# A change to a kernel

A Trainium2 kernel in Tile. Each change is traced through the code before it is run; then its result is given, and at the end why.

## The inputs

From the reference program:

~~~python
D_MODEL = 1024
BATCH = 1
SEQ = 256
DEPTH = 1
GLA_HEADS = 4
GLA_DK = D_MODEL // 8
GLA_DV = D_MODEL // 4
GLA_GATE_RANK = 16
GLA_GATE_TAU = 16.0
GLA_CHUNK = 64
GDN_HEADS = 8
GDN_DK = D_MODEL // 8
GDN_DV = D_MODEL // 8
GDN_CONV = 5
GDN_CHUNK = 64
N_GROUPS = 4
EXPERTS_PER_GROUP = 8
N_EXPERTS = N_GROUPS * EXPERTS_PER_GROUP
TOP_K = 2
D_EXPERT = D_MODEL // 4
MOE_BLOCK = 128
EPS = 1e-6
GLA_QK = GLA_HEADS * GLA_DK
GLA_V = GLA_HEADS * GLA_DV
GDN_QK = GDN_HEADS * GDN_DK
GDN_V = GDN_HEADS * GDN_DV
IN_SPLITS = (
    GLA_QK, GLA_QK, GLA_V, GLA_V,
    GLA_GATE_RANK, GLA_GATE_RANK,
    GDN_QK, GDN_QK, GDN_V, GDN_V,
    4 * GDN_HEADS,
    D_MODEL, D_MODEL,
)
D_IN = sum(IN_SPLITS)
DEPTH_2 = 2
RET_HEADS = 4
RET_HEAD_DIM = D_MODEL // 2 // RET_HEADS
RET_VALUE_DIM = D_MODEL // 2 // RET_HEADS
RET_CHUNK = 128
RET_WIDTH = RET_HEADS * RET_VALUE_DIM
WIN_Q_HEADS = 8
WIN_KV_HEADS = 2
WIN_HEAD_DIM = D_MODEL // 2 // WIN_Q_HEADS
WINDOW = 128
LN_EPS = 1e-5
def setup_inputs(seed=0):
    out = dict(first_inputs(seed))
    for name, value in second_inputs(seed + 1).items():
        if name != "x":
            out[name + "_2"] = value
    return out
def setup_inputs(seed=0):
    import zlib
    import numpy as np
    out = dict(_drawn_inputs(seed))
    spreads = {}
    factors = {'gdn_norm_w': 3.006,
     'ret_gn_gain_2': 23.306,
     'sink_logit_2': 34.142,
     'router_coarse_b_2': 26.691,
     'router_fine_b_2': 7.804}
    for name, (base, spread) in spreads.items():
        noise = np.random.default_rng([zlib.crc32(name.encode()), seed]).standard_normal(out[name].shape)
        drawn = base * np.exp(spread * noise) if base else spread * noise
        out[name] = jnp.asarray(drawn.astype(out[name].dtype))
    for name, factor in factors.items():
        out[name] = (out[name] * factor).astype(out[name].dtype)
    return out
~~~

## The kernel

This version passes the check below. Parts that the changes do not touch are left out, as marked.

~~~python
import math
from contextlib import ExitStack
import numpy as np
import concourse.bass as bass
import concourse.tile as tile
from concourse import mybir
from concourse._compat import with_exitstack
F32 = mybir.dt.float32
F32R = mybir.dt.float32r
I32 = mybir.dt.int32
AF = mybir.ActivationFunctionType
ALU = mybir.AluOpType
# ... lines 13 to 16 left out
D = 1024
KT = 8
EPS = 1e-6
LN_EPS = 1e-5
GN_EPS = 1e-6
NEG = -1e30
ALPHA = (2.0 * 2) ** 0.25
DIN = 9280
SLOTS = 64
NE = 32
WT0 = 6
WE = 14
WF = 10
LASTK = [[slice(0, 4), slice(4, KT)], [slice(0, 4), slice(4, 6), slice(6, KT)]]
LASTC = [slice(k * 256, (k + 1) * 256) for k in range(4)]
WL = (0,0,0,0,0)
# ... lines 33 to 40 stand in the diff
ORDER = "kkggqgqgvBgJvg"
C_GQ, C_GK, C_GV, C_GR = 0, 512, 1024, 2048
C_LR = 3072
C_DQ, C_DK, C_DV, C_DZ = 3104, 4128, 5152, 6176
C_DAB = 7200
C_MA, C_MB = 7232, 8256
def _pack(c):
    off, cols = {}, 0
    for k, v in c.items():
        off[k] = (cols, v.shape[1])
        cols += v.shape[1]
    return np.concatenate([np.asarray(v, np.float32) for v in c.values()], axis=1), off
def _constants():
    s = np.arange(P)[:, None]
    t = np.arange(P)[None, :]
    return _pack({"ident": s == t, "before": s < t, "ones": np.ones((P, P)),
# ... lines 57 to 87 left out
def _fourier_rows(w):
# ... lines 89 to 91 left out
    rows.append(np.concatenate([256 * g + k for g in range(4)]))
# ... lines 93 to 102 left out
class Kern:
    def __init__(self, ctx, tc, a, dbg=None):
# ... lines 105 to 112 left out
        self.chain = None
# ... lines 114 to 126 left out
    def rtile(self, dt=F32):
        pool = self.ring.pop(0)
        self.ring.append(pool)
# ... lines 130 to 132 left out
    def pj(self):
        return self.psA.tile([P, 2, 512], F32, name="pj", tag="pj")
    def pb(self):
        return self.psA.tile([P, 512], F32, name="pb", tag="pb")
    def ps(self, which=None):
        if which is None:
            which = self.pi = 1 - self.pi
        return self.psB.tile([P, 512], F32, name="ps", tag=f"ps{which}")
    def mm(self, *a, **k):
        ins = self.nc.tensor.matmul(*a, **k)
        return self.tc.keep_in_program_order(ins) if self.pin else ins
    def tr(self, out, src):
        ins = self.nc.tensor.transpose(out, src, self.ident)
        return self.tc.keep_in_program_order(ins) if self.pin else ins
    def split(self, pool, src, shape, tag, out=None, engine=None):
# ... lines 148 to 154 stand in the diff
            return f()
        with ExitStack() as es:
            es.enter_context(self.tc.high_priority())
            if engine in self.chain:
                es.enter_context(self.tc.issue_after(self.chain[engine]))
            ins = f()
        self.chain[engine] = ins.ins
        return ins
    def wsplit(self, wt, kt, n=512, out=None, engine=None):
        with self.tc.high_priority():
            return self.split(self.whl, wt[:, kt, 0:n], [P, n], "w", out, engine)
    def proj_tm(self, wt, hh, hl, n=512, order=range(KT), out=None, fill=None, ahead=()):
        ps = None
        if out is None:
            ps = self.pj()
            out = [ps[:, 0], ps[:, 1]]
        order = list(order)
        for i, kt in enumerate(order):
            wh, wl = ahead[i] if i < len(ahead) else self.wsplit(wt, kt, n)
            if fill is not None:
                fill(i)
            for tt in range(2):
                lh, ll = hh[:, kt, tt * P:(tt + 1) * P], hl[:, kt, tt * P:(tt + 1) * P]
                self.mm(out[tt][:, :n], lh, wh, start=i == 0, stop=False)
                self.mm(out[tt][:, :n], lh, wl, start=False, stop=False)
                self.mm(out[tt][:, :n], ll, wh, start=False, stop=i == KT - 1)
        return ps
    def proj_cm(self, wt, hh, hl, fill=None):
        ps = self.pj()
        for kt in range(KT):
            wh, wl = self.wsplit(wt, kt)
            if fill is not None:
                fill(kt)
            for i in range(4):
                o = ps[:, i // 2, (i % 2) * T:(i % 2 + 1) * T]
                cs = slice(i * P, (i + 1) * P)
                self.mm(o, wh[:, cs], hh[:, kt, :], start=kt == 0 and i % 2 == 0, stop=False, skip_group_check=True)
# ... lines 192 to 209 stand in the diff
        w = w.rearrange("(k p) c -> p k c", k=KT) if kp else w.rearrange("(p k) c -> p k c", k=KT)
        self.queue("sp", lambda: self.nc.sync.dma_start(v[:, :, :n], w[:, :, c0:c0 + n]))
        return v
    def transpose_split(self, src, hh, hl, cols, n=KT, scale=None):
        nc = self.nc
        for b in range(n // 2):
            ps = self.ps()
            pv = ps.rearrange("p (k t) -> p k t", k=2)
            for j in range(2):
                for tt in range(2):
                    nc.tensor.transpose(pv[:, j, tt * P:(tt + 1) * P], src[:, tt, cols(2 * b + j)], self.ident)
            if scale is None:
                ks = slice(2 * b, 2 * b + 2)
                last = nc.scalar.activation(hh[:, ks, :], pv, AF.Copy)
                nc.vector.tensor_tensor(hl[:, ks, :], pv, hh[:, ks, :].bitcast(F32), op=ALU.subtract)
                continue
            for j in range(2):
                kt = 2 * b + j
                last = nc.scalar.activation(hh[:, kt, :], pv[:, j, :], AF.Copy, scale=scale[:, kt:kt + 1])
                nc.vector.scalar_tensor_tensor(hl[:, kt, :], pv[:, j, :], scale[:, kt:kt + 1],
                                               hh[:, kt, :].bitcast(F32), op0=ALU.mult, op1=ALU.subtract)
        return last
    def rsqrt(self, out, ss, scale, eps, name):
# ... lines 233 to 238 left out
        for _ in range(3):
# ... lines 240 to 256 left out
    def mixer1(self):
# ... lines 258 to 261 left out
        m1 = outer.enter_context(tc.tile_pool(reuse_waits="tile", name="m1", bufs=1))
# ... lines 263 to 277 left out
        for o, src, n in ((0, C_LR, 16), (32, C_LR + 16, 16), (64, C_DAB, 32)):
            nc.sync.dma_start(ws[:, :, o:o + n], wv[:, :, src:src + n])
# ... lines 280 to 295 left out
        def bcast(dst, src, n):
            nc.gpsimd.dma_start(dst, bass.AP(tensor=src.tensor, offset=src.offset, ap=[[0, P], [1, n]]))
# ... lines 298 to 310 left out
        hh = m1.tile([P, KT, T], F32R, name="hh")
        hl = m1.tile([P, KT, T], F32R, name="hl")
# ... lines 313 to 320 left out
        for _ in range(WARM):
# ... lines 322 to 325 left out
        for tt in range(2):
            nc.scalar.activation(xn[:, tt, :], x[:, tt, :], AF.Square, accum_out=ss[:, tt:tt + 1])
            self.rsqrt(r[:, tt:tt + 1], ss[:, tt:tt + 1], 1.0 / D, EPS, f"n1{tt}")
            last = nc.vector.tensor_scalar(xn[:, tt, :], x[:, tt, :], r[:, tt:tt + 1], None, op0=ALU.mult)
        with tc.issue_after(last.ins):
            wsh, wsl = self.split(pe, ws, [P, KT, 96], "ws")
        self.first = self.transpose_split(xn, hh, hl, lambda kt: slice(kt, D, KT), scale=n1)
        pl = self.ps()
        for kt in range(KT):
            self.mm(pl[0:96, :T], wsh[:, kt, :], hh[:, kt, :], start=kt == 0, stop=False)
            self.mm(pl[0:96, :T], wsl[:, kt, :], hh[:, kt, :], start=False, stop=False)
            self.mm(pl[0:96, :T], wsh[:, kt, :], hl[:, kt, :], start=False, stop=kt == KT - 1)
        nc.vector.tensor_scalar(lrT, pl[0:64, :T], c1("onerow")[0:64, :], None, op0=ALU.add)
        dabT = pe.tile([P, T], F32, name="dabT")
        nc.scalar.activation(dabT[64:96, :], pl[64:96, :T], AF.Copy)
        pd = self.ps()
        for tt in range(2):
            nc.tensor.transpose(pd[:, tt * 32:tt * 32 + 32], dabT[64:96, tt * P:(tt + 1) * P],
                                self.ident[64:96, 64:96])
        nc.vector.tensor_copy(dab.rearrange("p t c -> p (t c)"), pd[:, 0:64])
        psc = self.ps()
        nc.tensor.transpose(psc[:, :120], cw, self.ident[:120, :120])
        nc.vector.tensor_copy(cwT, psc[:, :120])
        es.close()
        self.dump("dab", dab)
        dT = [self.big(f"dT{u}", [P, 2, 4, P]) if u < 2 else dp.tile([P, 2, 4, P], F32, name=f"dT{u}") for u in range(4)]
        self.gla(w_in, hh, hl, lrT, w2b, dab, alog, dtb, gnw, oa, dT)
# ... lines 353 to 359 stand in the diff
            def parts(ps):
                def first():
                    self.queue("act", lambda: nc.scalar.activation(th, ps, AF.Tanh, scale=0.5))
                    if not second:
                        self.queue("dve", lambda: nc.vector.scalar_tensor_tensor(s, s, 1.0, ps, op0=ALU.add,
                                                                                 op1=ALU.mult))
                return [first]
            def rest():
                if not second:
                    if br == 1:
                        for tt in range(2):
                            sv = s[:, tt].rearrange("p (h d) -> p h d", h=4)
                            nc.gpsimd.tensor_tensor(sv, sv, gnw[:, None, 256:384].to_broadcast([P, 4, P]), op=ALU.mult)
                    return
                nc.vector.scalar_tensor_tensor(s, th, 1.0, s, op0=ALU.add, op1=ALU.mult)
# ... lines 375 to 381 stand in the diff
                gate(*gates.pop(0))
        self.gdn(gd, w_in, hh, hl, cwT, dT, ob, more)
        self.load_router(a["moe_w_group"][0], a["moe_w_router"][0], a["norm2_w"][0])
        cols = [("n2", a["norm2_w"][0], "(p k) -> p k", KT), ("nf", a["norm_f_w"], "(p k) -> p k", KT)]
        for l in range(2):
            for n in ("gain", "bias"):
                cols.append((f"1{l}" + n, a[f"ln1_{n}_2"][l], "(p k) -> p k", KT))
        for n in ("gain", "bias"):
            cols.append(("20" + n, a[f"ln2_{n}_2"][0], "(k p) -> p k", KT))
        cols.append(("gn", a["ret_gn_gain_2"][0], "(k p) -> p k", 4))
        for n, src, lay, k in cols:
            self.vec[n] = self.cp.tile([P, k], F32, name="v" + n)
            nc.gpsimd.dma_start(self.vec[n], src.rearrange(lay, k=k))
        self.vec["sink"] = self.cp.tile([P, 8], F32, name="vsink")
        bcast(self.vec["sink"], a["sink_logit_2"][0], 8)
        nc.gpsimd.tensor_scalar(self.vec["gn"], self.vec["gn"], 0.5, None, op0=ALU.mult)
# ... lines 398 to 402 left out
        def combine(c, tt):
            cs = slice(c * 512, (c + 1) * 512)
            for h in range(4 * c, 4 * c + 4):
                gs = slice(h * P, (h + 1) * P)
                self.queue("dve", lambda: nc.vector.scalar_tensor_tensor(
                    ob[:, tt, h, :], ob[:, tt, h, :], self.of[:, tt, h:h + 1], x[:, tt, gs], op0=ALU.mult, op1=ALU.mult))
            o = ob[:, tt, 4 * c:4 * c + 4].rearrange("p h d -> p (h d)")
            self.queue("dve", lambda: nc.vector.tensor_tensor(oa[:, tt, cs], oa[:, tt, cs], o, op=ALU.add))
        def turn(c):
            ps = self.pj().rearrange("p a (k t) -> p (a k) t", k=2)
            for k in range(4):
                for tt in range(2):
                    kt = 4 * c + k
                    self.tr(ps[:, k, tt * P:(tt + 1) * P], oa[:, tt, kt * P:(kt + 1) * P])
            def evacuate():
                ks = slice(4 * c, 4 * c + 4)
                self.queue("act", lambda: nc.scalar.activation(mh[c], ps, AF.Copy))
                self.queue("dve", lambda: nc.vector.tensor_tensor(ml[:, ks, :], ps, mh[c].bitcast(F32),
                                                                  op=ALU.subtract))
# ... lines 422 to 431 stand in the diff
        then = {(0, 0): lambda: ev.pop()(),
                (0, 1): lambda: (last(), rest(), combine(1, 0)),
                (1, 0): lambda: combine(1, 1),
                (1, 1): lambda: ev.append(turn(1)),
                (0, 2): lambda: ev.pop()()}
        class Mh:
            def __getitem__(self, k):
                return mh[k[1] // 4][k[0], k[1] % 4, k[2]]
        for c in range(2):
            for q in range(2):
                w = [self.wsplit(wts[c], 2 * q + j) for j in range(2)]
                then[c, q]()
                for tt in range(2):
                    self.out_products(ps[c][tt], Mh(), ml, w, q, tt, q == 0, False)
        ws = {}
        sh, sl = (m1.tile([P, 2, 2, 512], F32R, name="w" + t, tag=t) for t in ("hh", "hl"))
# ... lines 448 to 460 left out
        self.chain = None
# ... lines 462 to 467 left out
    def gla(self, w_in, hh, hl, lrT, w2b, dab, alog, dtb, gnw, oa, dT):
# ... lines 469 to 475 left out
        for d in range(2):
            l = g4.tile([P, 2, 512], F32, name=f"la{d}")
            s = g4.tile([P, 2, 512], F32, name=f"sp{d}")
            for tt in range(2):
# ... lines 480 to 483 left out
                nc.vector.scalar_tensor_tensor(s[:, tt, :], pz, 0.0, l[:, tt, :], op0=ALU.max, op1=ALU.subtract)
            la.append(l)
            sp.append(s)
# ... lines 487 to 496 left out
        for d in range(2):
            last = nc.scalar.activation(sp[d], sp[d], AF.Exp, scale=-1.0)
        nc.vector.tensor_scalar(w, u, 1.0, None, op0=ALU.add)
        with tc.issue_after(last.ins):
# ... lines 501 to 505 left out
        nc.vector.scalar_tensor_tensor(lg, z72[:, 64:72], 0.0, L72[:, 64:72], op0=ALU.min, op1=ALU.subtract)
# ... lines 507 to 511 left out
        nc.vector.scalar_tensor_tensor(lb, z[:, :, 16:32], 0.0, L[:, :, 16:32], op0=ALU.min, op1=ALU.subtract)
# ... lines 513 to 541 left out
        for d in range(2):
            nc.vector.tensor_tensor(la[d], la[d], sp[d], op=ALU.subtract)
# ... lines 544 to 547 left out
        for d in range(2):
# ... lines 549 to 562 left out
            ep.append(e1)
            en.append(e2)
            dec.append(dc)
# ... lines 566 to 575 left out
        ps = self.proj_cm(self.gq, hh, hl)
# ... lines 577 to 579 left out
        ps = self.proj_cm(self.load_w(w_in, C_GK), hh, hl)
# ... lines 581 to 584 left out
        for c in range(2):
            ps = self.proj_tm(self.load_w(w_in, C_GV + c * 512), hh, hl)
            nc.scalar.activation(v[:, :, c * 512:(c + 1) * 512], ps, AF.Copy)
        kk, psc = [], []
        for d in range(2):
# ... lines 590 to 597 left out
            psc.append(pS)
# ... lines 599 to 607 left out
            kk.append(la[d])
# ... lines 609 to 619 left out
        S = [{}, {}]
        prev = [None, None]
        for step in range(3):
            Sn = [g4.tile([P, 4, 256], F32, name=f"S{d}{step}", tag=f"S{d}{step}" if step else f"sp{d}")
                  for d in range(2)]
            for hp in range(2):
                pk = [self.ps(), self.ps()]
                for h in range(2):
                    hh_ = 2 * hp + h
                    for d in range(2):
                        c = step if d == 0 else 3 - step
# ... lines 631 to 634 left out
                for d in range(2):
                    c = step if d == 0 else 3 - step
                    if step == 0:
# ... lines 638 to 645 left out
            for d in range(2):
                c = step if d == 0 else 3 - step
# ... lines 648 to 651 left out
        for tt in range(2):
            for hp in range(2):
                po = self.ps()
                ops = []
                for h in range(2):
                    hh_ = 2 * hp + h
                    ops.append((slice(0, P), h, PT[:, tt * 4 + hh_, :], v[:, tt, hh_ * 256:(hh_ + 1) * 256]))
                    for d in range(2):
                        for hf in range(2):
                            c = 2 * tt + hf
                            if c in S[d]:
                                ops.append((slice(64 * hf, 64 * hf + 64), h, ep[d][:, hh_, c * 64:c * 64 + 64],
# ... lines 664 to 671 left out
                                         accum_out=ss[:, tt, hh_:hh_ + 1])
            self.rsqrt(rr[:, tt], ss[:, tt], 1.0 / 256, EPS, f"gla{tt}")
            for h in range(4):
                o = oa[:, tt, h * 256:(h + 1) * 256]
                nc.vector.scalar_tensor_tensor(o, o, rr[:, tt, h:h + 1], gnw[:, 0:256], op0=ALU.mult, op1=ALU.mult)
        es.close()
    def gdn(self, gd, w_in, hh, hl, cwT, dT, ob, more):
        nc, tc, sm, c1 = self.nc, self.tc, self.sm, self.c1
        ones = self.c("ones")
        qT = gd.tile([P, 8, T], F32, name="qT")
        kT = gd.tile([P, 8, T], F32, name="kT")
        ktok = gd.tile([P, 2, 8, P], F32, name="ktok")
        vtok = ob
        CT = gd.tile([P, 32, P], F32, name="CT")
        def conv(g, c, dst, rest):
# ... lines 687 to 694 stand in the diff
                            self.queue("act", lambda: nc.scalar.activation(dst[:, i, :], pv[:, i, :], AF.Copy, scale=wk))
                            continue
                        o = k - 2
                        t0, t1 = max(0, -o), min(T, T - o)
# ... lines 699 to 705 stand in the diff
            self.chunk(True, wt, hh, hl, parts, after)
        def inv_norm(src, name):
            sq = gd.tile([P, 4, T], F32, name="sq", tag="sq")
            nc.scalar.activation(sq, src, AF.Square)
            pss = self.ps()
            first = True
            for h in range(4):
                for tt in range(2):
                    self.mm(pss[:, tt * 4 + h:tt * 4 + h + 1], sq[:, h, tt * P:(tt + 1) * P], ones[:, 0:1],
                            start=first, stop=True, skip_group_check=True)
                    first = False
            r = sm.tile([P, 2, 4], F32, name=name)
            self.rsqrt(r.rearrange("p t h -> p (t h)"), pss[:, 0:8], 1.0, EPS, name)
            return r
        def bc4(ap):
# ... lines 721 to 750 left out
        def inverse():
# ... lines 752 to 765 left out
            for j in range(31, 0, -1):
# ... lines 767 to 770 left out
                nc.gpsimd.tensor_tensor(R[:, 0:j, j:32], R[:, 0:j, j:32], t, op=ALU.subtract)
            inv.update(R=R, Mt=Mt)
        def blocks():
            R, Mt = inv["R"], inv["Mt"]
            rD = self.dram.tile([2, 32, P, 32], F32, name="rD")
            self.queue("act", lambda: nc.scalar.activation(Mt, R.rearrange("p r c -> p c r"), AF.Copy))
            for k, s in enumerate((R, Mt)):
                self.queue("act", lambda: nc.scalar.dma_start(rD[k].rearrange("b (j r) c -> (b j) r c", j=4), s))
            ud = gd.tile([P, 32, 32], F32, name="UD", tag="M")
            td = gd.tile([P, 32, 32], F32, name="TD", tag="R")
            for d in range(2):
                bs = slice(16 * d, 16 * d + 16)
                for o, k in ((ud, d), (td, 1 - d)):
                    self.queue("sp", lambda: nc.sync.dma_start(o[:, bs, :], rD[k, bs].rearrange("b p c -> p b c")))
            inv.update(UD=ud, TD=td)
        rq = []
        def queries(hg, q4):
            rq.append(inv_norm(q4, f"rq{hg}"))
# ... lines 789 to 804 left out
        def joins():
# ... lines 806 to 861 left out
                pV3 = pV.rearrange("p (i t) -> p i t", i=8)
                for d in range(2):
                    f, s = (half[0], half[1]) if d == 0 else (half[1], half[0])
                    b = 16 * d + 8 * n
                    nc.vector.tensor_copy(CT[f, b:b + 8, s], pV3[f])
        def key_chunk(hg):
            kc = gd.tile([P, 4, T], F32, name="cch", tag="cch", bufs=2)
            conv(1, hg, kc, lambda: (keys(hg, kc), inverse() if hg else None))
        def query_chunk(hg):
            q4 = qT[:, 4 * hg:4 * hg + 4, :]
            conv(0, hg, q4, lambda: queries(hg, q4))
        def value_chunk(hg):
            vc = gd.tile([P, 4, T], F32, name="cch", tag="cch", bufs=2)
            conv(2, hg, vc, lambda: values(hg, vc))
        n = {"k": 0, "q": 0, "v": 0}
        for step in ORDER:
# ... lines 878 to 889 stand in the diff
        eG, neG, eT = self.eG, self.neG, self.eT
        def ps3():
            return self.ps().rearrange("p (i t) -> p i t", i=4)
        S, vn, vt, St = {}, {}, {}, {}
        for step in range(2):
            for hg in range(2):
                hs = slice(4 * hg, 4 * hg + 4)
                for d in range(2):
                    tt = step if d == 0 else 1 - step
                    u = 2 * hg + tt
                    ts = slice(tt * P, (tt + 1) * P)
                    r = vtok[:, tt, hs, :]
                    if step == 1:
                        pk = ps3()
                        for i in range(4):
                            self.mm(pk[:, i, :], kT[:, 4 * hg + i, ts], S[hg, d][:, i, :], start=i == 0, stop=True,
# ... lines 906 to 920 left out
                    if step == 0:
# ... lines 922 to 968 left out
    def load_router(self, wg, wr, gain, bias=None):
        nc, cp = self.nc, self.cp
        queue = nc.gpsimd if bias is None else nc.scalar
        rw = cp.tile([P, KT, 36], F32, name="rw", tag="rw")
        gk = cp.tile([P, KT], F32, name="rgk", tag="rgk")
        queue.dma_start(rw[:, :, 0:4], wg.rearrange("(k p) c -> p k c", k=KT))
        queue.dma_start(rw[:, :, 4:36], wr.rearrange("(k p) c -> p k c", k=KT))
        queue.dma_start(gk, gain.rearrange("(k p) -> p k", k=KT))
        self.rw = rw
        if bias is not None:
# ... lines 979 to 983 left out
            queue.dma_start(bk, lnb.rearrange("(k p) -> p k", k=KT))
            for ap, o, n in ((cb, 0, 4), (fb, 4, 32)):
                queue.dma_start(rb[:, o:o + n], bass.AP(tensor=ap.tensor, offset=ap.offset, ap=[[0, P], [1, n]]))
# ... lines 987 to 997 left out
    def moe(self, ep, w_gate, w_up, w_down, hd, name, scale, shift=None, rows=None, alpha=None, later=None,
            spill=NE // 2):
        nc, tc, x = self.nc, self.tc, self.x
        J = hd // P
# ... lines 1002 to 1007 left out
        xh = [self.big("xh", [P, D], F32R) for _ in range(2)]
# ... lines 1009 to 1012 left out
        rev, ones, before, iota64 = (self.c(n) for n in ("rev8", "ones", "before", "iota64"))
# ... lines 1014 to 1028 left out
        def turn(b, tt):
            pv = self.ps(1).rearrange("p (k t) -> p k t", k=4)
            for j in range(4):
                kt = 4 * b + j
                self.tr(pv[:, j, :], x[:, tt, kt * P:(kt + 1) * P])
            nc.vector.bn_stats(st[:, tt, b, :], x[:, tt, b * 512:(b + 1) * 512])
            h = ep.tile([P, 4, P], F32, name="xt", tag="hid", bufs=2)
            nc.scalar.activation(h, pv, AF.Copy)
            return h
        def logits(b, tt, h):
            if b == 0:
                pls.append(self.ps(0)[:, 0:36])
# ... lines 1041 to 1070 left out
        def normal(tt):
# ... lines 1072 to 1080 left out
            nc.gpsimd.tensor_tensor(xl[:, tt, :], n, xh[tt].bitcast(F32), op=ALU.subtract)
# ... lines 1082 to 1086 left out
        def gather(g):
            st = ST[g]
            o = mp.tile([P, KT, 4 * SLOTS], F32, name="xg", tag="xg")
            pv = [self.pb().rearrange("p (k s) -> p k s", k=2) for _ in range(4)]
            def passes(kts, srcs):
                for s, tt in srcs:
                    src = s[tt] if s is xh else s[:, tt]
                    for kt in kts:
                        self.mm(pv[kt // 2][:, kt % 2, :], src[:, kt:D:KT], st[:, tt].rearrange("p e s -> p (e s)"),
# ... lines 1096 to 1098 left out
            def rest():
# ... lines 1100 to 1115 left out
            return rest
# ... lines 1117 to 1121 left out
        with tc.high_priority():
            hs = [turn(0, tt) for tt in range(2)]
# ... lines 1124 to 1128 left out
        with tc.high_priority():
            h = turn(1, 0)
# ... lines 1131 to 1137 left out
        with tc.high_priority():
            h = turn(1, 1)
# ... lines 1140 to 1159 left out
        def load_pair(i):
# ... lines 1161 to 1164 left out
            last = i - NE // 2
            parts = lambda w: LASTK[w is w_up] if last == -1 else [slice(0, KT)]
            def down(vs):
                for cs in {-1: LASTC, -2: [slice(0, 512), slice(512, D)]}.get(last, [slice(0, D)]):
                    for e, v in zip(es, vs):
                        load(v[:, :, cs], w_down[e].rearrange(kv, k=J)[:, :, cs])
                return vs
            if hd == 256:
                out = []
                for e in es:
# ... lines 1175 to 1177 left out
                    out.append(v)
                v = self.rtile().rearrange("p (m k c) -> p m k c", m=2, k=J)
                return out, None, down([v[:, 0], v[:, 1]])
            out = []
            for w in (w_gate, w_up):
                vs = [self.rtile().rearrange("p (k c) -> p k c", k=KT) for _ in es]
                for ks in parts(w):
                    for e, v in zip(es, vs):
                        load(v[:, ks], w[e].rearrange(kv, k=KT)[:, ks])
                out.append(vs)
            return out + [down([self.rtile().rearrange("p (k c) -> p k c", k=J) for _ in es])]
# ... lines 1189 to 1198 left out
        def products(i, p, q):
            wgt, wup, _ = p["w"]
# ... lines 1201 to 1206 left out
            for po, kt, rhs in ops:
                for n in range(2):
                    c = 128 * u + 64 * n
                    last = self.mm(po[rows2[n]], xg[g][:, kt, c:c + 64], rhs(n), start=kt == 0, stop=kt == KT - 1,
                                   skip_group_check=True)
            return last
        def due(i):
# ... lines 1214 to 1221 left out
        def slots(i):
# ... lines 1223 to 1232 left out
            S = mp.tile([P, 2, P], F32R, name="S", tag="S", bufs=2)
# ... lines 1234 to 1238 left out
        def outputs(hT, wdn, wsl, yh, yl, cs):
            o = self.pb()[:, :cs.stop - cs.start]
            for j in range(J):
                for n in range(2):
                    self.mm(o[rows2[n]], hT[:, j, rows2[n]], wdn[n][:, j, cs], start=j == 0, stop=j == J - 1,
                            skip_group_check=True)
            act = nc.scalar.activation(yh[:, cs], o, AF.Copy, scale=wsl)
            pinned(nc.vector.scalar_tensor_tensor(yl[:, cs], o, wsl, yh[:, cs].bitcast(F32), op0=ALU.mult,
                                                  op1=ALU.subtract))
            return act
        def experts(i, p, fill):
# ... lines 1250 to 1255 left out
            fill(0)
            pt = self.ps(1)
            for j in range(J):
                last = self.tr(pt[:, j * P:(j + 1) * P], hid[:, j:hd:J])
            if i == NE // 2 - 1:
                self.warm(last, WT2)
            hT = mp.tile([P, J, P], F32, name="hT", tag="hT")
            nc.scalar.activation(hT.rearrange("p j s -> p (j s)"), pt[:, :J * P], AF.Copy)
            fill(1)
# ... lines 1265 to 1269 left out
            for c, cs in enumerate(halves):
                for tt in range(2):
                    pc = self.ps(1)
                    self.mm(pc, S[:, tt, :], yh[:, cs], start=True, stop=False)
                    last = self.mm(pc, S[:, tt, :], yl[:, cs], start=False, stop=True)
# ... lines 1275 to 1279 left out
                fill(2 + c)
                if i == NE // 2 - 1:
                    end_stats((c,))
            if i == NE // 2 - 1:
                self.warm(last, WE)
            return act
        def last_pair(i):
            def preload(c, bank):
                ts = [bank()[:, :256] for _ in range(2)]
# ... lines 1289 to 1303 left out
            for j in range(J):
                self.tr(pt[:, j * P:(j + 1) * P], hid[:, j:hd:J])
            hT = mp.tile([P, J, P], F32, name="hT", tag="hT")
            nc.scalar.activation(hT.rearrange("p j s -> p (j s)"), pt[:, :J * P], AF.Copy)
# ... lines 1308 to 1310 left out
            def add(c):
                cs = LASTC[c]
                far = c in px
                pc = px[c] if far else [self.ps(1)[:, :cs.stop - cs.start] for _ in range(2)]
# ... lines 1315 to 1331 left out
        def beyond():
            n = nc.values_load(cmi[0:1, 0:1], min_val=0, max_val=T)
            with tc.If(n > SLOTS):
# ... lines 1335 to 1337 left out
                for b in range(2):
                    pv = [self.pb().rearrange("p (k t) -> p k t", k=2) for _ in range(2)]
# ... lines 1340 to 1349 left out
                with tc.For_i(0, NE, 1) as e:
                    wc = mp.tile([P, 2, 1], F32, name="wc", tag="wc")
                    nc.vector.tensor_copy(wc, Wo[:, :, bass.ds(e, 1)])
                    ys = [[self.pb(), self.pb()] for _ in range(2)]
                    for j in range(J):
# ... lines 1355 to 1368 left out
                        for tt in range(2):
                            for hf_ in range(2):
                                self.mm(ys[tt][hf_], hv[:, tt * P:(tt + 1) * P], t3[:, hf_], start=j == 0,
                                        stop=j == J - 1)
# ... lines 1373 to 1384 left out
        with tc.issue_after(act.ins), tc.issue_after(dve.ins):
# ... lines 1386 to 1389 left out
            nc.vector.tensor_tensor(ge, lg[:, :, 0:4], bc(gm, 4), op=ALU.subtract)
            nc.vector.tensor_tensor(w2, m2, m1, op=ALU.subtract)
# ... lines 1392 to 1412 left out
            cm, cmi = tl("cm", [P, 1]), tl("cmi", [P, 1], I32)
            nc.vector.tensor_reduce(cm, pc[:, 0:32], axis=AX.X, op=ALU.max)
            nc.vector.tensor_copy(cmi, cm)
        if merged:
# ... lines 1417 to 1420 left out
            for i in range(NE // 2):
                nxt = {}
                def fill(q):
                    if q == 0 and i + 1 < NE // 2:
                        nxt.update(start(i + 1))
                        if due(i):
                            places(i // 2 + 1)
                            nxt["gather"] = gather(i // 2 + 1)
                            return
                    if not due(i):
                        qs = (q,)
                    elif q == 1:
                        nxt["gather"]()
                        return
                    else:
                        qs = (2 * q - 4, 2 * q - 3)
                    if nxt:
                        for k in qs:
                            products(i + 1, nxt, k)
                last = experts(i, p, fill)
                p = nxt
                if i == 2 and later is not None:
                    with tc.issue_after(last.ins):
                        later()
            self.pin = False
        else:
            for i in range(NE // 2 - 1):
# ... lines 1448 to 1452 left out
                for q in range(4):
                    last = products(i, p, q)
                if due(i):
                    places(i // 2 + 1)
                    with tc.issue_after(last.ins):
                        gather(i // 2 + 1)()
                last = experts(i, p, lambda q: None)
                if i == 2 and later is not None:
                    with tc.issue_after(last.ins):
                        later()
# ... lines 1463 to 1466 left out
    def keep_warm(self, n, ps=None):
        ps = self.ps() if ps is None else ps
        for _ in range(n):
            self.mm(ps[:, 0:P], self.ident, self.ident, start=True, stop=True, skip_group_check=True)
    def warm(self, after, n):
        ps = self.ps()
        with self.tc.issue_after(after.ins):
            for _ in range(n):
                self.mm(ps[:, 0:P], self.ident, self.ident, start=True, stop=True, skip_group_check=True)
    def open_moe(self, l):
# ... lines 1477 to 1479 left out
        if l == 0:
            self.steps = self.moe(ep, a["moe_w_gate"][0], a["moe_w_up"][0], a["moe_w_down"][0], 256, "1",
                                  scale=self.vec["n2"], later=lambda: self.load_router2(0))
        else:
            sc, sh = self.vec[f"1{l - 1}gain"], self.vec[f"1{l - 1}bias"]
            self.steps = self.moe(ep, *(a[f"expert_w_{n}_2"][l - 1] for n in ("gate", "up", "down")), 512, str(1 + l),
                                  scale=sc, shift=sh, rows=self.rows, alpha=ALPHA,
                                  later=lambda: self.load_router2(l), spill=NE // 4)
        next(self.steps)
    def rest_of_moe(self, mp):
        try:
            self.steps.send(mp)
        except StopIteration as e:
            return e.value
    def moe1(self):
        nc, tc, a, x = self.nc, self.tc, self.a, self.x
        with ExitStack() as es:
# ... lines 1497 to 1499 left out
            for _ in range(4):
                next(self.steps)
# ... lines 1502 to 1514 left out
    def row_bcast(self, b, src):
        nc = self.nc
        nc.gpsimd.dma_start(b[0:1, :], bass.AP(tensor=src.tensor, offset=src.offset, ap=[[D, 1], [1, D]]))
        nc.gpsimd.partition_broadcast(b, b[0:1, :])
        return b
    def ln_rows(self, which, l):
        return [self.row_bcast(self.big("ln" + n, [P, D]) if which == 2 else
                               self.cp.tile([P, D], F32, name="ln" + n, tag="ln" + n),
                               self.a[f"ln{which}_{n}_2"][l]) for n in ("gain", "bias")]
# ... lines 1524 to 1528 left out
    def residual_out(self, w, hh, hl, order, l, after):
        x = self.x
        wts = [self.load_w(w, c * 512, kp=True) for c in range(2)]
        lo = self.rtile(F32R).rearrange("p (k c) -> p k c", k=KT)
        step = lambda: next(self.steps)
# ... lines 1534 to 1539 left out
        self.chain = after
        ps = self.proj_tm(wts[0], hh, hl, order=order)
# ... lines 1542 to 1544 left out
        ps = self.pj()
        qs = [q // 2 for q in order[::2]]
        ws = {}
        for i, q in enumerate(qs):
            t = "w" + "hl"[i % 2]
            ws[q] = [self.wsplit(wts[1], 2 * q + j, out=(self.whl.tile([P, 512], F32R, name=t, tag=t), lo[:, 2 * i + j, :]))
                     for j in range(2)]
        self.chain = None
        for tt in range(2):
            for i, q in enumerate(qs):
                self.out_products(ps[:, tt], hh, hl, ws[q], q, tt, q == qs[0], q == qs[-1])
                if (tt, i) in ((0, 1), (0, 3), (1, 0), (1, 1)):
                    step()
# ... lines 1558 to 1564 left out
    def out_products(self, out, hh, hl, w, q, tt, first, last):
        for j, (wh, wl) in enumerate(w):
            lh, ll = hh[:, 2 * q + j, tt * P:(tt + 1) * P], hl[:, 2 * q + j, tt * P:(tt + 1) * P]
            self.mm(out, lh, wh, start=first and j == 0, stop=False)
            self.mm(out, lh, wl, start=False, stop=False)
            self.mm(out, ll, wh, start=False, stop=last and j == 1)
    def mixer2(self):
# ... lines 1572 to 1574 left out
        keep = es.enter_context(tc.tile_pool(reuse_waits="tile", name="mx2h", bufs=1))
# ... lines 1576 to 1595 left out
        hh = keep.tile([P, KT, T], F32R, name="hh")
        hl = keep.tile([P, KT, T], F32R, name="hl")
        wt = self.load_w(w_in, 2048)
        ahead = [self.wsplit(wt, kt, engine=nc.gpsimd) for kt in range(4)]
        self.transpose_split(x, hh, hl, lambda kt: slice(kt, D, KT), scale=self.vec["nf"])
# ... lines 1601 to 1605 left out
        def rope(out, src, j, q, dd, cos, sin):
            v = src.rearrange("p t (j q w d) -> p t j q w d", j=j, q=q, w=2)
# ... lines 1608 to 1610 left out
            for tt in range(2):
# ... lines 1612 to 1615 left out
                nc.vector.tensor_tensor(o1, o1, t[:, tt], op=ALU.subtract)
# ... lines 1617 to 1619 left out
        def to_channels(src, dst, n):
            for g in range(0, n, 2):
                pt = self.ps()
                m = min(2, n - g)
                for i in range(m):
                    for tt in range(2):
                        nc.tensor.transpose(pt[:, i * T + tt * P:i * T + (tt + 1) * P],
                                            src[:, tt, (g + i) * P:(g + i + 1) * P], self.ident)
                nc.scalar.activation(dst[:, g:g + m, :], pt[:, :m * T].rearrange("p (i t) -> p i t", i=m), AF.Copy)
        ps = self.proj_tm(wt, hh, hl, ahead=ahead)
        rope(rt, ps, 2, 4, 32, cos64, sin64)
        to_channels(rt, qbT, 4)
        ps = self.proj_tm(self.load_w(w_in, 2560, 256), hh, hl, 256)
# ... lines 1633 to 1639 left out
        def window(tt):
            po = self.ps()
            for pp in range(2):
# ... lines 1643 to 1657 left out
                nc.vector.tensor_tensor(m, skv[:, pp], m, op=ALU.subtract)
# ... lines 1659 to 1688 left out
        for i, dst in enumerate((qaT, kaT)):
            rt = mp.tile([P, 2, 512], F32, name="rt", tag="rt")
            ps = self.proj_tm(self.load_w(w_in, i * 512), hh, hl)
            rope(rt, ps, 1, 4, 64, cos128, sin128)
            to_channels(rt, dst, 4)
        ps = self.proj_tm(self.load_w(w_in, 1024), hh, hl)
        nc.scalar.activation(va, ps, AF.Copy)
        PT = []
        for hp in range(2):
# ... lines 1698 to 1705 left out
            for i in range(2):
# ... lines 1707 to 1713 left out
                PT.append(dm[:, i])
# ... lines 1715 to 1718 left out
        for tt in range(2):
# ... lines 1720 to 1728 left out
            for h in range(4):
                nc.vector.tensor_scalar(ya[:, tt, h * P:(h + 1) * P], py[:, h * P:(h + 1) * P],
                                        mv[:, tt, h, 0:1], rs[:, tt, h:h + 1], op0=ALU.subtract, op1=ALU.mult)
        ps = self.proj_tm(self.load_w(w_in, 1536), hh, hl)
# ... lines 1733 to 1737 left out
        ch = keep.tile([P, KT, T], F32R, name="ch", tag="hh")
        cl = keep.tile([P, KT, T], F32R, name="cl", tag="hl")
# ... lines 1740 to 1744 left out
    def mixer3(self):
# ... lines 1746 to 1748 left out
        keep = es.enter_context(tc.tile_pool(reuse_waits="tile", name="mx3h", bufs=1))
# ... lines 1750 to 1772 left out
        after = {"act": act.ins, "dve": dve.ins}
        xc = [self.big("xc", [P, 4, 256]) for _ in range(2)]
# ... lines 1775 to 1787 left out
        p128 = [self.ps(1) for _ in range(2)]
        yh = keep.tile([P, 2, 4, T], F32R, name="yTh")
        yl = keep.tile([P, 2, 4, T], F32R, name="yTl", tag="xT")
        for b in range(2):
# ... lines 1792 to 1805 left out
            nc.vector.tensor_tensor(y[:, 0, gs, :], pa, bs[:, gs, :], op=ALU.subtract)
# ... lines 1807 to 1809 left out
            nc.vector.tensor_tensor(yl[:, :, gs, :], y[:, :, gs, :], yh[:, :, gs, :].bitcast(F32), op=ALU.subtract)
# ... lines 1811 to 1814 left out
    def moe2(self, l):
        nc, tc, a, x = self.nc, self.tc, self.a, self.x
        with ExitStack() as es:
# ... lines 1818 to 1831 left out
            for c, cs in ((0, slice(0, 512)), (2, LASTC[2]), (3, LASTC[3])):
                v = px.get(c, [x[:, tt, cs] for tt in range(2)])
                nc.vector.tensor_scalar(x[:, 0, cs], v[0], mu[:, 0:1], r[:, 0:1], op0=ALU.subtract, op1=ALU.mult)
                nc.scalar.activation(x[:, 1, cs], v[1], AF.Identity, scale=r[:, 1:2], bias=nmr)
    def finish(self, mu, r, nmr, px):
# ... lines 1837 to 1845 left out
        for tt, cs in ((0, slice(0, 512)), (0, half), (1, slice(0, 512))):
            v = x[:, tt, cs]
            for w, s, g in [(v, v, gain[:, cs])] if cs != half else [(x[:, tt, LASTC[c]], px[c][tt], gain[:, LASTC[c]])
                                                                     for c in (2, 3)]:
                nc.vector.scalar_tensor_tensor(w, s, mu[:, tt:tt + 1], g, op0=ALU.subtract, op1=ALU.mult)
# ... lines 1851 to 1853 left out
    def ln_affine(self):
        for c in range(2):
            cs = slice(c * 512, (c + 1) * 512)
            for row, op in zip(self.rows, (ALU.mult, ALU.add)):
# ... lines 1858 to 1863 left out
    def ring_more(self, n=1):
# ... lines 1865 to 1867 left out
        es.callback(lambda: [self.ring.remove(pool) for _ in range(n)])
        return es
    def const_pool(self, src):
        es = ExitStack()
        pool = es.enter_context(self.tc.tile_pool(reuse_waits="tile", name="cst23", bufs=1))
        self.c2 = pool.tile(list(src.shape), F32, name="c2")
        self.nc.gpsimd.dma_start(self.c2, src)
# ... lines 1875 to 1895 left out
def kernel(**inputs):
# ... lines 1897 to 1901 left out
    given["w_fourier"] = _fourier_rows(given.pop("w_out_fourier_2")[0])
# ... lines 1903 to 1911 left out
~~~

## The check

Each version is built for the chip and then run in the instruction-level simulator with its race detector on. The run must end, and the outputs must be finite and agree with the reference within bounds. A version can fail by a data race, a semaphore race, a deadlock, NaN or inf, wrong values, a read of memory that it has not written, or a refusal by the build. The simulator fills memory that was never written with NaN and refuses most reads of bytes that still belong to an earlier tile. Tile gives a tile its slot at its first write; tiles of one tag take their slots in the order in which the code first writes them, while other ready work may be reordered; a deadlock over slots is found when the kernel is built.

## Change 1, to the kernel above

~~~diff
--- before.py
+++ after.py
@@ -33,8 +33,8 @@
 WA = 5
 WT3 = 4
 RINGB = 5
-LASTF = (0, 0, 0, 0, 2, 1, 1, 1)
-FILL = {True: (0, 0, 1, 1, 1, 1, 1, 1), False: (0, 0, 1, 1, 1, 1, 1, 1)}
+LASTF = (5, 6, 7)
+POS = {"B": 10, "J": 3, True: (3, 3, 4, 4, 5, 5, 6, 6, 7, 7), False: (3, 4)}
 WARM = 20
 WT1 = 8
 WT2 = 6
@@ -148,7 +148,8 @@
         nc = self.nc
         hi, lo = out or [pool.tile(shape, F32R, name=tag + t, tag=tag + t) for t in "hl"]
         self.queue("act", lambda: nc.scalar.activation(hi, src, AF.Copy))
-        self.queue("dve", lambda: (engine or nc.vector).tensor_tensor(lo, src, hi.bitcast(F32), op=ALU.subtract))
+        self.queue("pool" if engine else "dve",
+                   lambda: (engine or nc.vector).tensor_tensor(lo, src, hi.bitcast(F32), op=ALU.subtract))
         return hi, lo
     def queue(self, engine, f):
         if self.chain is None:
@@ -192,18 +193,19 @@
                 self.mm(o, wh[:, cs], hl[:, kt, :], start=False, stop=False, skip_group_check=True)
                 self.mm(o, wl[:, cs], hh[:, kt, :], start=False, stop=kt == KT - 1, skip_group_check=True)
         return ps
-    def chunk(self, cm, wt, hh, hl, parts, rest, n=None):
+    def chunk(self, cm, wt, hh, hl, parts, rest):
         if self.chain is None:
-            self.chain, self.todo = {}, []
-        n = n or FILL[cm]
-        def fill(q):
-            for _ in range(min(n[q], len(self.todo))):
-                self.todo.pop(0)()
+            self.chain, self.todo, self.tick = {}, [], 0
+        def fill(_):
+            self.flush(self.tick)
+            self.tick += 1
         ps = (self.proj_cm if cm else self.proj_tm)(wt, hh, hl, fill=fill)
-        self.todo += parts(ps) + [rest]
-    def flush(self):
-        while self.todo:
-            self.todo.pop(0)()
+        self.later(POS[cm], parts(ps) + [rest])
+    def later(self, at, steps):
+        self.todo = sorted(self.todo + [(self.tick + k, f) for k, f in zip(at, steps, strict=True)], key=lambda e: e[0])
+    def flush(self, tick=math.inf):
+        while self.todo and self.todo[0][0] <= tick:
+            self.todo.pop(0)[1]()
     def load_w(self, w, c0, n=512, kp=False):
         t = self.rtile()
         v = t.rearrange("p (k c) -> p k c", k=KT)
@@ -353,7 +355,7 @@
         self.dump("oa", oa)
         gd = scr.enter_context(tc.tile_pool(reuse_waits="tile", name="gd", bufs=1, side="right"))
         gx = x.rearrange("p t (c w) -> p c t w", c=2)
-        def gate(br, c, second, n=None):
+        def gate(br, c, second):
             s = gx[:, c]
             wt = self.load_w(w_in, ((C_GR, C_DZ), (C_MA, C_MB))[second][br] + c * 512)
             th = self.cp.tile([P, 2, 512], F32, name="gth", tag="lngain") if second else s
@@ -375,7 +377,7 @@
                 if br == 0:
                     cs = slice(c * 512, (c + 1) * 512)
                     nc.vector.tensor_tensor(oa[:, :, cs], oa[:, :, cs], s, op=ALU.mult)
-            self.chunk(False, wt, hh, hl, parts, rest, n)
+            self.chunk(False, wt, hh, hl, parts, rest)
         gates = [(br, c, second) for br in range(2) for c in range(2) for second in range(2)]
         def more(n):
             for _ in range(n):
@@ -422,10 +424,10 @@
             return evacuate
         more(len(gates) - 1)
         ev = []
-        self.todo += [lambda: combine(0, 0), lambda: combine(0, 1), lambda: ev.append(turn(0))]
+        self.later(LASTF, [lambda: combine(0, 0), lambda: combine(0, 1), lambda: ev.append(turn(0))])
         self.pin = True
-        gate(*gates.pop(0), n=LASTF)
-        (last, rest), self.todo = self.todo, []
+        gate(*gates.pop(0))
+        ((_, last), (_, rest)), self.todo = self.todo, []
         wts = [self.load_w(a["w_out"][0], c * 512, kp=True) for c in range(2)]
         po = self.pj()
         ps = [[po[:, 0], po[:, 1]], [self.ps(), self.ps()]]
@@ -687,8 +689,8 @@
             wt = self.load_w(w_in, C_DQ + g * D + c * 512)
             def parts(ps):
                 pv = ps.rearrange("p a (k t) -> p (a k) t", k=2)
-                def tap(k):
-                    for i in range(4):
+                def tap(k, heads):
+                    for i in heads:
                         ct = g * 8 + c * 4 + i
                         wk = cwT[:, k * 24 + ct:k * 24 + ct + 1]
                         if k == 2:
@@ -699,7 +701,8 @@
                         self.queue("dve", lambda: nc.vector.scalar_tensor_tensor(
                             dst[:, i, t0:t1], pv[:, i, t0 + o:t1 + o], wk, dst[:, i, t0:t1], op0=ALU.mult,
                             op1=ALU.add))
-                return [lambda k=k: tap(k) for k in (2, 0, 1, 3, 4)]
+                two = (range(0, 2), range(2, 4))
+                return [lambda: tap(2, range(4))] + [lambda k=k, h=h: tap(k, h) for k in (0, 1, 3, 4) for h in two]
             def after():
                 nc.scalar.activation(dst, dst, AF.Silu)
                 rest()
@@ -878,12 +881,12 @@
             if step == "g":
                 more(1)
             elif step in "BJ":
-                self.todo.append(blocks if step == "B" else joins)
+                self.later([POS[step]], [blocks if step == "B" else joins])
             else:
                 {"k": key_chunk, "q": query_chunk, "v": value_chunk}[step](n[step])
                 n[step] += 1
-        if ORDER[-1] == "v":
-            self.flush()
+                due = self.todo[-1][0]
+        self.flush(due)
         self.gdn_scan(gd, CT, dT, kT, qT, ktok, vtok, rq, ob)
     def gdn_scan(self, gd, CT, atn, kT, qT, ktok, vtok, rq, ob):
         nc, sm = self.nc, self.sm
~~~

### Trace

1. The hunks in diff order.
 - Constants: `FILL` goes, `POS` arrives, and `LASTF` becomes three tick offsets.
 - `split`: the chain key becomes "pool" when `engine` is given; it touches the `lo` tile of the w tags.
 - `chunk`/`later`/`flush`: a list of (tick, step) replaces counted pops; it moves readers of the `pj` PSUM tiles.
 - `gate`: the `n` argument is dropped.
 - Mixer tail: combine and turn are placed by `LASTF`, and the last two steps are unpacked from pairs.
 - `conv`: each tap other than 2 is cut into head pairs over `dst[:, i, ...]`.
 - `gdn` loop: B and J get ticks, and the end becomes `self.flush(due)`.

2. Is "pool" a key that breaks a chain? The only printed caller passing an engine is `ahead = [self.wsplit(wt, kt, engine=nc.gpsimd) ...]` in `mixer2`. `self.chain = None` stands at the end of `mixer1` and in `residual_out`, and `queue` then does `return f()`. Were a chain live, `if engine in self.chain` guards the first use. The operands are still SBUF, so GpSimd stays legal.

3. Do the lengths fit `strict=True`? Conv parts: one entry for tap 2, plus 4 taps × 2 pairs = 8, plus `rest`, which is 10; `POS[True]` has 10. Gate: `[first]` plus `rest` is 2, and `POS[False]` has 2. `LASTF` has 3 for three lambdas. B and J have one each. All match. `math.inf` has its import.

4. Conv values. For heads 0..3, `tap(2, range(4))` writes `dst` whole by ACT; then the pairs for k = 0, 1, 3, 4 accumulate. `lambda k=k, h=h` binds both loop variables, and the queued lambdas run inside `queue`, so `i`, `t0` and `t1` are current. Per head the order is 2, 0, 1, 3, 4, as before, so the rounding is unchanged. `sorted` is stable with `key=lambda e: e[0]`: entries at one tick keep list order and functions are never compared. Every head thus has its tap 2 write before any accumulate.

5. First trips. The first step of `ORDER` is k; `chunk` sees no chain and sets tick 0. Chunk 0 (k) runs ticks 0..7 with an empty list. Its steps land at 8+3..8+7 = 11..15. Chunk 1 (k) covers 8..15 and runs them all, Silu and `keys(0)` last at 15. Chunk 1's own steps land at 19..23 inside chunk 2 (g), with `inverse` at 23. Chunk 2's gate steps land at 27 and 28 in chunk 3.

6. Does any `pj` tile live longer than before? The old counts popped 6 conv steps at indices 2..7 of the next chunk; the new ones run at 3..7. The last reader, tap 4 of heads 2 and 3, still precedes `after` at index 7. So chunk i's PSUM reads are all emitted before chunk i+2 calls `self.pj()`. A gate's `first` moves from index 2 to 3, still inside the next chunk. At most two tiles are open during ordinary chunks, as before. The buffer count is left out, but the demand does not rise.

7. Middle: v, B, g, J, v, g. Numbering gives v = chunk 8, ending at tick 72. B gets 82. Chunk 9 (g) covers 72..79 and runs v's steps at 75..79. Its own steps get 83 and 84; J is added at tick 80, so 83. In the second v (80..87) the order is B at 82, gate `first` at 83, J at 83, gate `rest` at 84. The old order was B, `first`, `rest`, J, so J has overtaken `rest`.

8. Can that swap matter? This gate is the fifth, (1, 0, False). Its `rest` is the branch `if br == 1:` with `nc.gpsimd.tensor_tensor(sv, sv, gnw...)`, touching `x` and `gnw` only; it takes no PSUM tile, so the ps0/ps1 alternation is unchanged. `first`, which reads the `pj` tile, still precedes J. `blocks` sets `UD` and `TD` through `inv.update` before `joins`. The body of `joins` is mostly left out, but the printed tail writes `CT`. Dependencies between the two would be tracked by Tile in the new traced order, which prevents a race but would not restore the old order; the swap is harmless only if `joins` does not touch what `rest` touches.

9. Does the DRAM round trip in `blocks` lose its order? The stores are on "act" and the loads on "sp"; the tile `rD` is tracked, and the semaphore waits are generated. The Trainium skill states that DMAs on one queue are not ordered in completion; nothing here relies on that, because the load depends on the tracked store. `blocks` keeps index 2 of this chunk, as before.

10. End of `gdn`. The second v ends at tick 88 with steps 91..95. `due = self.todo[-1][0]`: B, the gate and J have been drained by 87, so the last entry is 95. The last g covers 88..95 and drains it, `values(1, vc)` included. `flush(95)` then finds only this gate's 99 and 100, and stops. `gdn_scan` follows with `CT`, `ktok`, `vtok` and `rq` all written, as in the passing version, where the gate's two steps were also left over.

11. Tail. Six gates are consumed, leaving two. `more(1)` runs gate (1,1,False) over 96..103; the earlier gate's steps run at 99 and 100. Tick is then 104; its own steps get 107 and 108, `LASTF` gives 109, 110, 111. The last gate covers 104..111 and runs all five: `first`, `rest`, combine(0,0), combine(0,1), turn(0). Combine for c = 0 reads `x` columns finished at tick 100. `turn(0)` takes its `pj` after `first` read the older one, at fill 7 as before.

12. Unpacking. After that chunk the list holds exactly (115, parts[0]) and (116, rest). `((_, last), (_, rest)), self.todo = self.todo, []` evaluates the right side first and matches two pairs. `ev` holds one evacuation for `then[0, 0]`.

13. Can the chains close a cycle? Every `issue_after` edge goes from an earlier traced instruction on an engine to a later one. Data edges and slot order within a tag also follow the traced order, and the change permutes that order only as listed. `cch` with two buffers: its tiles are first written by tap 2 in the order k0, k1, v0, v1, each freed through work already traced. No printed edge points backward.

14. Weighing. No step found a fault: counts match, each step runs once, the PSUM demand does not rise and per-head arithmetic is identical. The riskiest new access is `joins` moving ahead of the gate's `rest`; stable sorting in `later` keeps it behind `blocks` and behind `first`, which closes it. The remaining doubt is the left-out body of `joins` and the scheduler's slot search. The forecast is a pass.

Verdict before the run: it passes the check (chance of passing: 93 in 100).

### Result

The version passed the check.

## Why change 1 passed

A near version read memory that it had not written, or went out of bounds:

~~~text
RuntimeError: Attempt to read data for sbuf tensor ob_120 (id: 21) accessed memory that's uninitialized
~~~

From that version to this one (the hunks that bear on the fault; 3 others are left out):

~~~diff
--- before.py
+++ after.py
@@ -34,6 +34,6 @@
 WT3 = 4
 RINGB = 5
-LASTF = (0, 0, 0, 0, 2, 1, 1, 1)
-FILL = {True: (1, 1, 1, 1, 1, 1, 1, 1), False: (1, 1, 1, 1, 1, 1, 1, 1)}
+LASTF = (5, 6, 7)
+POS = {"B": 10, "J": 3, True: (3, 3, 4, 4, 5, 5, 6, 6, 7, 7), False: (3, 4)}
 WARM = 20
 WT1 = 8
@@ -194,16 +194,17 @@
                 self.mm(o, wl[:, cs], hh[:, kt, :], start=False, stop=kt == KT - 1, skip_group_check=True)
         return ps
-    def chunk(self, cm, wt, hh, hl, parts, rest, n=None):
+    def chunk(self, cm, wt, hh, hl, parts, rest):
         if self.chain is None:
-            self.chain, self.todo = {}, []
-        n = n or FILL[cm]
-        def fill(q):
-            for _ in range(min(n[q], len(self.todo))):
-                self.todo.pop(0)()
+            self.chain, self.todo, self.tick = {}, [], 0
+        def fill(_):
+            self.flush(self.tick)
+            self.tick += 1
         ps = (self.proj_cm if cm else self.proj_tm)(wt, hh, hl, fill=fill)
-        self.todo += parts(ps) + [rest]
-    def flush(self):
-        while self.todo:
-            self.todo.pop(0)()
+        self.later(POS[cm], parts(ps) + [rest])
+    def later(self, at, steps):
+        self.todo = sorted(self.todo + [(self.tick + k, f) for k, f in zip(at, steps, strict=True)], key=lambda e: e[0])
+    def flush(self, tick=math.inf):
+        while self.todo and self.todo[0][0] <= tick:
+            self.todo.pop(0)[1]()
     def load_w(self, w, c0, n=512, kp=False):
         t = self.rtile()
@@ -881,10 +882,10 @@
                 more(1)
             elif step in "BJ":
-                self.todo.append(blocks if step == "B" else joins)
+                self.later([POS[step]], [blocks if step == "B" else joins])
             else:
                 {"k": key_chunk, "q": query_chunk, "v": value_chunk}[step](n[step])
                 n[step] += 1
-        if ORDER[-1] == "v":
-            self.flush()
+                due = self.todo[-1][0]
+        self.flush(due)
         self.gdn_scan(gd, CT, dT, kT, qT, ktok, vtok, rq, ob)
     def gdn_scan(self, gd, CT, atn, kT, qT, ktok, vtok, rq, ob):
~~~

The easiest place to break is the end of `gdn`: `gdn_scan` reads `vtok`, which is `ob`, so both value chunks' last steps must have run.

A conv now queues 10 steps, and a chunk has 8 fill points. In the near version `FILL` popped one step per point. Counted through `ORDER`, the second v starts with 6 steps queued, runs them and adds its 10. The last g pops 8, leaving tap 4 of heads 2 and 3 and `after`, hence `values(1, vc)`. `ORDER[-1]` is "g", so `if ORDER[-1] == "v"` skipped the flush, and `gdn_scan` was traced with `values(1, vc)` still queued. The message names `ob_120` as uninitialized. It does not name the reader; likely it is the scan's `vtok[:, tt, hs, :]` for heads 4 to 7.

Here `POS[True]` ends at 7 and puts two steps on one tick, so all 10 drain within the following chunk. The second v ends at tick 88, its steps fall at 91 to 95, and the last g covers 88 to 95. `due` is 95, and `self.flush(due)` would run any leftover value step while leaving the gate's 99 and 100 queued.

The rule, every deferred writer traced before its reader, comes from the code and the message. A simulator pass settles nothing about the chip.

The trace in hindsight. Step 10 decided it: value steps at 91 to 95, drained before `gdn_scan`. Step 3's count of 10 steps is the other half. Recounted, one detail of step 6 is too general: a gate's `first` moves from index 2 to 3 for most gates, but the fifth gate's was already at 3, behind B, and the seventh's moves from 4 under the old `LASTF` to 3. Its conclusion stands. Step 14 named `joins` passing the gate's `rest` as the riskiest access; the near run shows that the value chunk's last step was the more exposed place, which step 10 had closed. Step 8 rested partly on the left-out body of `joins`, and steps 6 and 13 on an unseen buffer count and on edges not all printed; for this version the pass settles those in the build and simulator only.

To carry over. When deferred work is cut into more steps, count steps queued against steps run per chunk to the end of the order, and check that the last writer is emitted before the reader that follows the loop.
